# A change to a kernel

A Trainium2 kernel in Tile. Each change is traced through the code before it is run; then its result is given, and at the end why.

## The inputs

From the reference program:

~~~python
D_MODEL = 1024
BATCH = 1
SEQ = 1024
DEPTH = 1
CHUNK = 64
WIDTH_A = D_MODEL // 2
HEAD_DIM_A = 128
N_HEADS_A = WIDTH_A // HEAD_DIM_A
CONV_K = 4
WIDTH_B = D_MODEL - WIDTH_A
HEAD_DIM_B = 64
N_HEADS_B = WIDTH_B // HEAD_DIM_B
IDX_HEADS = 8
IDX_DIM = 64
TOPK_KEYS_MAX = 256
Q_BLOCK = 128
REL_BUCKETS = 32
REL_MAX_DIST = 1024
N_EXPERTS = 32
TOP_K = 4
D_FF_EXPERT = 1024
SWIGLU_ALPHA = 1.702
SWIGLU_LIMIT = 7.0
MOE_BLOCK = 128
EPS = 1e-6
IN_SPLITS = (3 * WIDTH_A, WIDTH_A, N_HEADS_A, N_HEADS_A, 3 * WIDTH_B, IDX_HEADS * IDX_DIM, IDX_DIM, IDX_HEADS)
D_IN = 3 * WIDTH_A + WIDTH_A + 2 * N_HEADS_A + 3 * WIDTH_B + IDX_HEADS * IDX_DIM + IDX_DIM + IDX_HEADS
kernel_name = "hybrid_gdn_dsa_moe_block"
_drawn_inputs = setup_inputs
def setup_inputs(seed: int = 0) -> dict:
    key = jax.random.key(seed)
    ks = jax.random.split(key, 24)
    f32 = jnp.float32
    nrm = lambda k, shape, s: jax.random.normal(k, shape, f32) * s
    D = D_MODEL
    return {
        'x': nrm(ks[0], (BATCH, SEQ, D), 1.0),
        'c': nrm(ks[1], (BATCH, D), 1.0),
        'rel_bias': nrm(ks[2], (REL_BUCKETS, N_HEADS_B), 0.5),
        'mod_w': nrm(ks[3], (DEPTH, D, 6 * D), 0.5 * D ** -0.5),
        'mod_b': nrm(ks[4], (DEPTH, 6 * D), 0.02),
        'norm_mix_w': 1.0 + nrm(ks[5], (DEPTH, D), 0.02),
        'norm_ffn_w': 1.0 + nrm(ks[6], (DEPTH, D), 0.02),
        'w_in': nrm(ks[7], (DEPTH, D, D_IN), D ** -0.5),
        'conv_w': nrm(ks[8], (DEPTH, CONV_K, 3 * WIDTH_A), 0.5),
        'a_log': jnp.log(jax.random.uniform(ks[9], (DEPTH, N_HEADS_A), f32, 1.0, 16.0)),
        'dt_bias': nrm(ks[10], (DEPTH, N_HEADS_A), 0.1),
        'gdn_norm_w': 1.0 + nrm(ks[11], (DEPTH, HEAD_DIM_A), 0.02),
        'q_norm_w': 1.0 + nrm(ks[12], (DEPTH, HEAD_DIM_B), 0.02),
        'k_norm_w': 1.0 + nrm(ks[13], (DEPTH, HEAD_DIM_B), 0.02),
        'w_out': nrm(ks[14], (DEPTH, D, D), D ** -0.5),
        'router_w': nrm(ks[15], (DEPTH, D, N_EXPERTS), D ** -0.5),
        'router_b': nrm(ks[16], (DEPTH, N_EXPERTS), 0.01),
        'w1': nrm(ks[17], (DEPTH, N_EXPERTS, D, 2 * D_FF_EXPERT), D ** -0.5),
        'b1': nrm(ks[18], (DEPTH, N_EXPERTS, 2 * D_FF_EXPERT), 0.02),
        'w2': nrm(ks[19], (DEPTH, N_EXPERTS, D_FF_EXPERT, D), D_FF_EXPERT ** -0.5),
        'b2': nrm(ks[20], (DEPTH, N_EXPERTS, D), 0.02),
    }
def setup_inputs(seed=0):
    import zlib
    import numpy as np
    out = dict(_drawn_inputs(seed))
    spreads = {}
    factors = {'rel_bias': 3.423,
     'norm_mix_w': 5.654,
     'norm_ffn_w': 12.367,
     'a_log': 3.345,
     'dt_bias': 8.0,
     'gdn_norm_w': 8.0,
     'q_norm_w': 8.0,
     'k_norm_w': 8.0,
     'router_b': 27.218,
     'b1': 27.709,
     'b2': 64.0}
    for name, (base, spread) in spreads.items():
        noise = np.random.default_rng([zlib.crc32(name.encode()), seed]).standard_normal(out[name].shape)
        drawn = base * np.exp(spread * noise) if base else spread * noise
        out[name] = __import__('jax').numpy.asarray(drawn.astype(out[name].dtype))
    for name, factor in factors.items():
        out[name] = (out[name] * factor).astype(out[name].dtype)
    return out
~~~

## The kernel

This version passes the check below. Parts that the changes do not touch are left out, as marked.

~~~python
import math
from contextlib import ExitStack
import ml_dtypes
import numpy as np
import concourse.bass as bass
import concourse.tile as tile
from concourse import mybir
from concourse.masks import make_identity
F32 = mybir.dt.float32
F32R = mybir.dt.float32r
BF = mybir.dt.bfloat16
I32 = mybir.dt.int32
AF = mybir.ActivationFunctionType
ALU = mybir.AluOpType
AX = mybir.AxisListType
PSUM = bass.MemoryType.PSUM
DRAM = bass.MemoryType.DRAM
P = 128
T = 1024
D = 1024
NT = T // P
KD = D // P
NH_A = 4
NH_B = 8
NE = 32
# ... lines 26 to 29 left out
ALPHA = 1.702
ITER = 12
STOP = None
LAG2 = 2
# ... lines 34 to 43 stand in the diff
def prepare(x, c, rel_bias, mod_w, mod_b, norm_mix_w, norm_ffn_w, w_in, conv_w, a_log, dt_bias,
            gdn_norm_w, q_norm_w, k_norm_w, w_out, router_w, router_b, w1, b1, w2, b2):
    f = lambda t: np.ascontiguousarray(np.asarray(t))
    A = {}
    A['x'] = f(x).reshape(T, D)
# ... lines 49 to 93 left out
        same = (r >> (k + 1)) == (c >> (k + 1))
# ... lines 95 to 97 left out
def bcast_rows(ap, n, off=0, parts=P):
    return bass.AP(tensor=ap.tensor, offset=ap.offset + off, ap=[[0, parts], [1, n]])
def mix(*streams):
    st = [[iter(g), n, 0] for g, n in streams]
# ... lines 102 to 111 left out
    for _ in stream:
        pass
class K:
    def __init__(self, nc, tc, A, out, dbg):
        self.nc, self.tc, self.A, self.out, self.dbg = nc, tc, A, out, dbg
        self.es = ExitStack()
# ... lines 118 to 120 left out
    def build(self):
        nc, tc, A = self.nc, self.tc, self.A
        with ExitStack() as es:
            self.cp = cp = es.enter_context(tc.tile_pool(name="const", bufs=1))
            self.dr = es.enter_context(tc.tile_pool(name="dram", bufs=1, space=DRAM))
            self.ident = cp.tile([P, P], F32, name="ident")
# ... lines 127 to 134 left out
            self.dQK = dt("dQK", [8, P, T])
            self.dV = dt("dV", [T, 512])
            self.dM = dt("dM", [4, D])
# ... lines 138 to 144 stand in the diff
                    self.lin = self.mp.tile([P, NT, 32], F32, name="lin")
                    self.masks = [self.mp.tile([P, P * (i + 1)], BF, name=f"mask{i}") for i in range(NT)]
                    em.enter_context(self.phase1())
                    yp = es.enter_context(self.pool("yT"))
# ... lines 149 to 156 left out
    def pool(self, name, bufs=1, **kw):
        return self.tc.tile_pool(name=name, bufs=bufs, reuse_waits="tile", **kw)
    def split(self, raw, hi, lo):
        nc = self.nc
        nc.scalar.copy(hi, raw)
        nc.vector.tensor_tensor(lo, raw, hi, op=ALU.subtract)
    def mm3(self, ps, xh, xl, yh, yl, n=KD):
# ... lines 164 to 168 left out
    def phase1(self):
        nc, tc, A = self.nc, self.tc, self.A
        with ExitStack() as es:
# ... lines 172 to 200 left out
                ps = pmm.tile([P, 512], F32, name="mm")
# ... lines 202 to 223 left out
                r = raw.tile([P, KD, 256], F32, name="raw")
                nc.sync.dma_start(r[:, :, :n], src)
                wh = wp.tile([P, KD, 256], F32R, name="wh")
                wl = wp.tile([P, KD, 256], F32R, name="wl")
# ... lines 228 to 251 left out
                ps = pmm.tile([P, 512], F32, name="mm")
# ... lines 253 to 258 left out
                ps = pmm.tile([P, 512], F32, name="mm")
# ... lines 260 to 265 left out
            sm = kp.tile([P, T], F32, name="narrow")
# ... lines 267 to 269 left out
                    ps = pmm.tile([P, 512], F32, name="mm")
# ... lines 271 to 287 left out
            pl = pmm.tile([P, 512], F32, name="mm")
# ... lines 289 to 345 left out
                    ps = pmm.tile([P, 512], F32, name="mm")
# ... lines 347 to 350 left out
            def square(sq, u, *rest):
# ... lines 352 to 357 left out
                waiting.append((sh, sl) + rest)
# ... lines 359 to 479 left out
        nc.vector.tensor_scalar(v, ss, scale, EPS, op0=ALU.mult, op1=ALU.add)
        nc.vector.tensor_scalar(y, v.bitcast(I32), 1, None, op0=ALU.logical_shift_right)
# ... lines 482 to 500 left out
    def topk(self, sc, st):
        nc, tc = self.nc, self.tc
        NB = 6
        lo, mx, dl, mid, cnt, half, ex, up, need = (st.tile([P, NB], F32, name=n, bufs=1) for n in
                                                    ("lo", "mx", "dl", "mid", "cnt", "half", "ex", "up", "need"))
# ... lines 506 to 515 left out
        def count(b, at):
            nc.vector.tensor_scalar(one()[:, :P * (b + 1)], sc[b], at[:, b - 2:b - 1], 0.0, op0=ALU.is_ge, op1=ALU.add,
                                    accum_out=cnt[:, b - 2:b - 1])
# ... lines 519 to 584 left out
        nc.vector.tensor_reduce(exm, self.ex, axis=AX.X, op=ALU.max)
# ... lines 586 to 599 left out
        nc, tc, A = self.nc, self.tc, self.A
# ... lines 601 to 607 left out
                bank = lambda: self.pg.tile([P, 512], F32, name="mm")
# ... lines 609 to 624 left out
        nc, A = self.nc, self.A
# ... lines 626 to 646 left out
        nc.scalar.activation(e, t, AF.Exp, scale=-1.0)
# ... lines 648 to 650 left out
        same = gp.tile([P, NT, NH_A], I32, name="gsame")
        nc.vector.tensor_scalar(same, u, 0.0, None, op0=ALU.is_equal)
# ... lines 653 to 665 left out
        blk = gp.tile([P, P], F32, name="gblk")
# ... lines 667 to 671 left out
        self.blk = blk
        nc.gpsimd.affine_select(cum, blk, pattern=[[1, P]], compare_op=ALU.is_ge, fill=0.0, base=0, channel_multiplier=-1)
        nc.gpsimd.affine_select(one, blk, pattern=[[-1, P]], compare_op=ALU.is_gt, fill=0.0, base=0, channel_multiplier=1)
# ... lines 675 to 679 left out
        ps = psum.tile([P, 512], F32, name="mm")
# ... lines 681 to 688 left out
        pr = psum.tile([P, 512], F32, name="mm")
# ... lines 690 to 700 left out
        ps = psum.tile([P, 512], F32, name="mm")
# ... lines 702 to 722 left out
        nc.gpsimd.affine_select(self.id16, self.id16, pattern=[[1, 16], [-1, 16]], compare_op=ALU.not_equal, fill=1.0, base=0,
                                channel_multiplier=0)
    def turns(self, gp, name, shape, n, bufs):
        return (gp if n % bufs else self.ep).tile(shape, F32, name=f"{name}{n % bufs}", bufs=1)
    def gdn_pre(self, gp, n, d, bank):
        nc, ep = self.nc, self.ep
        h, half = divmod(n, 2)
# ... lines 730 to 732 left out
        if True:
# ... lines 734 to 789 left out
            WQ = self.turns(gp, "WQ", [P, 4, 2, P], n, 3)
# ... lines 791 to 794 left out
    def gdn_solve(self, gp, n, q):
        nc, A, pg = self.nc, self.A, self.pg
        (h, half), rr = divmod(n, 2), n % 2
        flat = lambda t: t.rearrange("p a b -> p (a b)")
        bank = lambda: pg.tile([P, 512], F32, name="mm")
# ... lines 800 to 807 left out
        src = self.dA[h, half]
# ... lines 809 to 823 left out
        if True:
# ... lines 825 to 845 left out
            U = big("U", 2)
# ... lines 847 to 860 left out
        h, half = divmod(n, 2)
        bank = lambda: pg.tile([P, 512], F32, name="mm")
# ... lines 863 to 898 left out
        h, half = divmod(n, 2)
# ... lines 900 to 912 left out
            ps = pg.tile([P, 512], F32, name="mm")
# ... lines 914 to 919 left out
        nc, A = self.nc, self.A
# ... lines 921 to 925 left out
        pair = self.pairs[j]
# ... lines 927 to 948 left out
        src = self.dT[2 * j + e]
        nc.sync.dma_start(Tb, bass.AP(tensor=src.tensor, offset=src.offset + 127, ap=[[TLEN - 1, P], [1, T]]))
        pair[e] = Sq, K2, Tb
        yield
    def dsa_values(self, dp, j):
        pair = self.pairs[j]
# ... lines 955 to 958 left out
    def dsa(self, dp):
# ... lines 960 to 962 left out
        behind = []
        turned = []
        blocks = [(h, b) for h in range(NH_B) for b in range(NT)]
# ... lines 966 to 968 left out
            L = dp.tile([P, T], F32, name="L", bufs=LAG + 2)
# ... lines 970 to 973 left out
        for at, (h, b) in enumerate(blocks + [(None, None)] * (LAG + LAG2)):
# ... lines 975 to 1000 left out
            if len(behind) == LAG or behind and h is None:
                pL = behind[0].pop("L")
                PT = []
                pb = behind[0]["b"]
                for j0 in range(0, pb + 1, 4):
                    nj = min(4, pb + 1 - j0)
                    ps = self.pt.tile([P, 512], F32, name="tr")
                    for t in range(nj):
                        nc.tensor.transpose(ps[:, t * P:(t + 1) * P], pL[:, (j0 + t) * P:(j0 + t + 1) * P], self.ident)
                    PT.append(dp.tile([P, 4, P], F32, name="PT", bufs=PTB))
# ... lines 1011 to 1013 left out
            if len(turned) > LAG2 or turned and h is None:
                PT, q = turned.pop(0)
                pj, pe, pb, pv, pyo, pr = (q[n] for n in ("j", "e", "b", "v", "yo", "r"))
                po = self.pt.tile([P, 512], F32, name="tr")
# ... lines 1018 to 1020 left out
                if pe == 1 and pb % 4 == 3:
                    ps = self.pt.tile([P, 512], F32, name="tr")
                    for t in range(4):
                        nc.tensor.transpose(ps[:, t * P:(t + 1) * P], pyo[:, pb - 3 + t].rearrange("p e d -> p (e d)"), self.ident)
                    nc.scalar.copy(self.yT[:, 4 + pj, P * (pb - 3):P * (pb + 1)], ps)
            if h is not None:
                behind.append(dict(j=j, e=e, b=b, v=v, yo=yo, L=L, r=mx[:, 4:5]))
# ... lines 1028 to 1047 stand in the diff
            pmm = es.enter_context(self.pool("p3mm", 2, space=PSUM))
            pbig = es.enter_context(self.pool("p3big", 2, space=PSUM))
            self.rings()
            wo = list(zip(self.hi, self.lo))
            wo += [tuple(hp.tile([P, 2, 512], F32R, name=f"{n}{i}") for n in ("wohi", "wolo")) for i in range(NW, 8)]
# ... lines 1053 to 1058 left out
            it32 = hp.tile([P, NE], F32, name="it32")
            nc.gpsimd.iota(it32, pattern=[[1, NE]], base=0, channel_multiplier=0, allow_small_or_imprecise_dtypes=True)
            before = hp.tile([P, P], BF, name="before")
            onesb = hp.tile([P, P], BF, name="onesb")
# ... lines 1063 to 1068 stand in the diff
                c = slice(i * P, (i + 1) * P)
                yh = st.tile([P, KD, P], F32R, name="yh")
                yl = st.tile([P, KD, P], F32R, name="yl")
                self.split(self.yT[:, :, c], yh, yl)
# ... lines 1073 to 1084 left out
            nf = st.tile([P, D], F32, name="x2", bufs=3)
# ... lines 1086 to 1088 left out
            self.g2b = g2b = self.wp.tile([P, D], F32, name="g2b")
# ... lines 1090 to 1092 left out
            c0 = hp.tile([P, NE], F32, name="c0")
# ... lines 1094 to 1099 left out
                pg = pmm.tile([P, 512], F32, name="x2T")
# ... lines 1101 to 1106 left out
                    pb = pmm.tile([P, 512], F32, name="x2T")
# ... lines 1108 to 1111 left out
            for i in range(NT):
# ... lines 1113 to 1120 left out
                if i == 0:
                    nc.scalar.dma_start(g2b, bcast_rows(self.dM, D, 3 * D))
                    b2f = st.tile([P, D], F32, name="x2", bufs=3)[:96]
# ... lines 1124 to 1128 left out
                    pc = pmm.tile([P, 512], F32, name="mm")
                    for k in range(KD):
                        nc.tensor.matmul(pc[:, :NE], cT[:, 0, k:k + 1].to_broadcast([P, P]), rw[:, k], start=(k == 0), stop=(k == KD - 1))
                    nc.vector.tensor_tensor(c0, c0, pc[:, :NE], op=ALU.add)
                    rws = hp.tile([P, KD, NE], F32, name="rws")
                    nc.gpsimd.tensor_tensor(rws, rw, cT[:, 1, :, None].to_broadcast([P, KD, NE]), op=ALU.mult)
# ... lines 1135 to 1141 stand in the diff
                top = ExitStack()
                if i == NT - 1:
                    top.enter_context(tc.high_priority(200))
                x2 = st.tile([P, D], F32, name="x2", bufs=3)
                hT = st.tile([P, KD, P], F32, name="hT2", bufs=1)
                for q in range(2):
# ... lines 1148 to 1150 left out
                    pt = pmm.tile([P, 512], F32, name="x2T")
# ... lines 1152 to 1168 left out
                pl = pmm.tile([P, 512], F32, name="mm")
# ... lines 1170 to 1175 left out
                i8 = st.tile([P, 8], mybir.dt.uint32, name="ri8")
                nc.vector.max(m8, lg)
# ... lines 1178 to 1184 stand in the diff
                nc.vector.tensor_reduce(M, E4.rearrange("p k n -> p n k"), axis=AX.X, op=ALU.add)
                Mb = st.tile([P, NE], BF, name="rMb")
                nc.vector.tensor_copy(Mb, M)
                pp_ = pmm.tile([P, 512], F32, name="mm")
                nc.tensor.matmul(pp_[:, :NE], before, Mb, start=True, stop=False)
                nc.tensor.matmul(pp_[:, :NE], onesb, mtot, start=False, stop=True)
                mt = st.tile([P, NE], BF, name="mtot2")
                nc.vector.tensor_tensor(mt, mtot, Mb, op=ALU.add)
                mtot = mt
# ... lines 1194 to 1223 stand in the diff
    def rings(self):
        wp = self.wp
        self.lo = [wp.tile([P, 2, 512], F32R, name=f"lo{i}") for i in range(2)]
        self.raw = [wp.tile([P, 4, 512], F32, name=f"raw{i}") for i in range(4)]
        self.hi = [wp.tile([P, 2, 512], F32R, name=f"hi{i}") for i in range(NW)]
        self.lo += [wp.tile([P, 2, 512], F32R, name=f"lo{i}") for i in range(2, NW)]
# ... lines 1230 to 1233 left out
    def moe_consts(self, st):
        nc, A, wp = self.nc, self.A, self.wp
        nc.gpsimd.tensor_scalar(self.g2b, self.g2b, 1.0 / ALPHA, None, op0=ALU.mult)
        self.bias = wp.tile([P, 1024], F32R, name="bias")
        self.sel = wp.tile([P, 2, NE], F32R, name="sel")
        for c in range(4):
            b = st.tile([P, 256], F32, name="braw", bufs=1)
            s = slice(256 * c, 256 * c + 256)
            for r in range(4):
                c0 = 1024 * (r // 2) + 256 * c
# ... lines 1244 to 1248 left out
        sel = st.tile([P, 2, NE], F32, name="selr", bufs=1)
# ... lines 1250 to 1253 left out
        self.c7 = wp.tile([P, 2], F32, name="c7")
        nc.gpsimd.memset(self.c7[:, 0:1], 7.0)
        nc.gpsimd.memset(self.c7[:, 1:2], 7.0 * ALPHA)
    def split_ring(self, g):
# ... lines 1258 to 1403 stand in the diff
            pt = self.ptr.tile([P, 512], F32, name="tr")
            for k in range(4):
                nc.tensor.transpose(pt[:, k * P:(k + 1) * P], xg[:, (4 * q + k) * P:(4 * q + k + 1) * P], self.ident)
            p4 = pt.rearrange("p (a b) -> p a b", a=4)
            nc.scalar.copy(xT[:, 0, 4 * q:4 * q + 4], p4)
            nc.vector.tensor_tensor(xT[:, 1, 4 * q:4 * q + 4], p4, xT[:, 0, 4 * q:4 * q + 4], op=ALU.subtract)
    def transpose_half(self, xg, xT):
        nc = self.nc
        pt = self.ptr.tile([P, 512], F32, name="tr")
        for k in range(KD):
            nc.tensor.transpose(pt[:, k * 64:(k + 1) * 64], xg[0:64, k * P:(k + 1) * P], self.ident[0:64, 0:64])
# ... lines 1415 to 1508 stand in the diff
    import concourse.tile as _tile
    from concourse import mybir as _mybir
# ... lines 1511 to 1521 left out
~~~

## The check

Each version is built for the chip and then run in the instruction-level simulator with its race detector on. The run must end, and the outputs must be finite and agree with the reference within bounds. A version can fail by a data race, a semaphore race, a deadlock, NaN or inf, wrong values, a read of memory that it has not written, or a refusal by the build. The simulator fills memory that was never written with NaN and refuses most reads of bytes that still belong to an earlier tile. Tile gives a tile its slot at its first write; tiles of one tag take their slots in the order in which the code first writes them, while other ready work may be reordered; a deadlock over slots is found when the kernel is built. The race detector takes semaphore waits and drains, with what follows from them, as order. Queue order serves between TensorE's matmuls and transposes, except in the row-tile case below; on another engine it does not order a compute instruction's write after an earlier compute instruction's read, whatever the distance. It also counts as data races, when nothing orders them, two engines on one PSUM bank and 32-partition quadrant, reads included; two matmuls from different row tiles of one tiling mode into one bank and quadrant; and two Pool instructions in which different Q7 cores both read or both write the same 16 partitions, the cores being counted from each operand's start partition. A wait on an engine's compute instruction covers its earlier compute instructions. Most reads of SBUF or PSUM bytes last written under another tensor's name are refused, padding included.

## Change 1, to the kernel above

~~~diff
--- before.py
+++ after.py
@@ -34,10 +34,9 @@
 PTB = 5
 LAG = 1
 ROWS = T + P
-NI = 4
 NS = 12
 KEEP = 1
-NR, NW, LOOK = 10, 5, 4
+NR, NW, LOOK = 10, 7, 5
 def col_order():
     qkv_a, z, b, a, qkv_b, qi, ki, wi = np.split(np.arange(4176), np.cumsum([1536, 512, 4, 4, 1536, 512, 64]))
     return qkv_a, z, b, a, qkv_b, qi, ki, wi
@@ -138,7 +137,8 @@
             self.dS = dt("dS", [24, T])
             self.dRQ = dt("dRQ", [24, T])
             self.dGC = dt("dGC", [NH_A, T])
-            self.dH = dt("dH", [ROWS, D])
+            self.dH = dt("dH", [T, D])
+            self.dL = dt("dL", [P * NE * 8, 2], I32)
             if True:
                 with ExitStack() as em:
                     self.mp = em.enter_context(self.pool("mixc", side="right"))
@@ -1028,20 +1028,9 @@
             yield
     def phase3(self):
         nc, tc, A, pp = self.nc, self.tc, self.A, self.pp
-        self.posm = pp.tile([P, NT, NE], F32, name="posm")
-        self.R = R = pp.tile([P, NT, NE, 6], BF, name="R")
-        self.slot = pp.tile([P, 256], BF, name="slot")
-        self.pidx = pp.tile([P, 2], F32, name="pidx")
         self.cnt = pp.tile([P, NE], I32, name="cnt")
-        self.ga = [[pp.tile([P, 1], F32, name=f"ga{b}{i}") for i in range(NI)] for b in range(2)]
-        self.ix = [[pp.tile([P, 1], I32, name=f"ix{b}{i}") for i in range(NI)] for b in range(2)]
-        nc.gpsimd.iota(self.slot, pattern=[[1, 256]], base=0, channel_multiplier=0, allow_small_or_imprecise_dtypes=True)
-        nc.gpsimd.iota(self.pidx[:, 0:1], pattern=[[0, 1]], base=T, channel_multiplier=1, allow_small_or_imprecise_dtypes=True)
-        nc.gpsimd.iota(self.pidx[:, 1:2], pattern=[[0, 1]], base=0, channel_multiplier=-1, allow_small_or_imprecise_dtypes=True)
-        nc.gpsimd.memset(R[:, :, :, 2], 1.0)
-        for i in range(NT):
-            nc.gpsimd.memset(R[:, i, :, 0], float(i * P - T))
-            nc.gpsimd.iota(R[:, i, :, 1], pattern=[[0, NE]], base=0, channel_multiplier=1, allow_small_or_imprecise_dtypes=True)
+        self.ga0 = pp.tile([P, 1], F32, name="ga0")
+        self.ix0 = pp.tile([P, 1], I32, name="ix0")
         with ExitStack() as es:
             hp = es.enter_context(self.pool("p3h", 1))
             st = es.enter_context(self.pool("p3s", 2))
@@ -1063,6 +1052,23 @@
             nc.gpsimd.memset(onesb, 1.0)
             nc.gpsimd.affine_select(before, onesb, pattern=[[1, P]], compare_op=ALU.is_gt, fill=0.0, base=0, channel_multiplier=-1)
             oh0 = hp.tile([P, NT, P], BF, name="oh0")
+            pos0 = hp.tile([P, NT], F32, name="pos0")
+            R0 = hp.tile([P, NT, 6], BF, name="R0")
+            slot = hp.tile([P, P], BF, name="slot")
+            pidx = hp.tile([P, 2], F32, name="pidx")
+            tok = hp.tile([P, NT], I32, name="tok")
+            nc.gpsimd.iota(slot, pattern=[[1, P]], base=0, channel_multiplier=0, allow_small_or_imprecise_dtypes=True)
+            nc.gpsimd.iota(pidx[:, 0:1], pattern=[[0, 1]], base=T, channel_multiplier=1, allow_small_or_imprecise_dtypes=True)
+            nc.gpsimd.iota(pidx[:, 1:2], pattern=[[0, 1]], base=0, channel_multiplier=-1, allow_small_or_imprecise_dtypes=True)
+            nc.gpsimd.iota(tok, pattern=[[P, NT]], base=0, channel_multiplier=1)
+            nc.gpsimd.memset(R0[:, :, 2], 1.0)
+            for i in range(NT):
+                nc.gpsimd.memset(R0[:, i, 0:1], float(i * P - T))
+                nc.gpsimd.iota(R0[:, i, 1:2], pattern=[[0, 1]], base=0, channel_multiplier=1, allow_small_or_imprecise_dtypes=True)
+            free = st.tile([P, D], F32, name="x2", bufs=3).bitcast(I32)[:, 0:16 * NE].rearrange("p (e c) -> p e c", c=2)
+            nc.gpsimd.iota(free[:, :, 0], pattern=[[0, NE * 8]], base=T, channel_multiplier=1)
+            nc.gpsimd.memset(free[:, :, 1], 0)
+            nc.gpsimd.dma_start(self.dL.rearrange("(p e) c -> p e c", p=P), free)
             mtot = hp.tile([P, NE], BF, name="mtot")
             nc.gpsimd.memset(mtot, 0.0)
             def project(i):
@@ -1135,7 +1141,6 @@
                 if i == 2:
                     zrow = st.tile([P, D], F32, name="x2", bufs=3)
                     nc.gpsimd.memset(zrow, 0.0)
-                    nc.gpsimd.dma_start(self.dH[T:ROWS], zrow)
                     nc.gpsimd.dma_start(self.out[T:ROWS], zrow)
                 if i == 3:
                     self.moe_consts(st)
@@ -1178,7 +1183,7 @@
                 nc.vector.max_index(i8, m8, lg)
                 f8 = st.tile([P, 4], F32, name="rf8")
                 nc.vector.tensor_copy(f8, i8[:, 0:4])
-                E4 = st.tile([P, 4, NE], F32, name="rE4", bufs=1)
+                E4 = st.tile([P, 4, NE], F32, name="rE4", bufs=2)
                 nc.vector.tensor_tensor(E4, it32[:, None, :].to_broadcast([P, 4, NE]), f8[:, :, None].to_broadcast([P, 4, NE]),
                                         op=ALU.is_equal)
                 M = st.tile([P, NE], F32, name="rM", bufs=1)
@@ -1194,30 +1199,54 @@
                 gt = st.tile([P, 6], F32, name="rgt")
                 nc.vector.tensor_scalar(gt[:, 4:5], m8[:, 0:1], -1.0, None, op0=ALU.mult)
                 nc.scalar.activation(gt[:, 0:4], m8[:, 0:4], AF.Exp, bias=gt[:, 4:5], accum_out=gt[:, 5:6])
-                E = st.tile([P, NE], F32, name="rE", bufs=1)
-                nc.vector.scalar_tensor_tensor(E, pp_[:, :NE], 1.0, M, op0=ALU.add, op1=ALU.mult)
-                nc.vector.tensor_scalar(self.posm[:, i], E, -1.0, None, op0=ALU.add)
-                self.placed = nc.vector.tensor_scalar(oh0[:, i], self.slot[:, :P], self.posm[:, i, 0:1], None, op0=ALU.is_equal)
+                E = st.tile([P, 1], F32, name="rE", bufs=1)
+                nc.vector.scalar_tensor_tensor(E, pp_[:, 0:1], 1.0, M[:, 0:1], op0=ALU.add, op1=ALU.mult)
+                nc.vector.tensor_scalar(pos0[:, i:i + 1], E, -1.0, None, op0=ALU.add)
+                self.placed = nc.vector.tensor_scalar(oh0[:, i], slot, pos0[:, i:i + 1], None, op0=ALU.is_equal)
                 nc.vector.reciprocal(gt[:, 5:6], gt[:, 5:6])
-                nc.vector.tensor_scalar(gt[:, 0:4], gt[:, 0:4], gt[:, 5:6], None, op0=ALU.mult)
-                nc.vector.tensor_tensor(E4, E4, gt[:, 0:4, None].to_broadcast([P, 4, NE]), op=ALU.mult)
+                pair = st.tile([P, 4, 2], I32, name="pair", bufs=3)
+                gates = pair.bitcast(F32)[:, :, 1]
+                nc.vector.tensor_scalar(gates, gt[:, 0:4], gt[:, 5:6], None, op0=ALU.mult)
+                Eg = st.tile([P, 4, NE], F32, name="rE4", bufs=2)
+                nc.vector.tensor_tensor(Eg, E4, gates[:, :, None].to_broadcast([P, 4, NE]), op=ALU.mult)
                 G3 = st.tile([P, 3, NE], F32, name="rG", bufs=3)
-                G = G3[:, 0]
-                nc.vector.tensor_reduce(G, E4.rearrange("p k n -> p n k"), axis=AX.X, op=ALU.add)
+                nc.vector.tensor_reduce(G3[:, 0], Eg.rearrange("p k n -> p n k"), axis=AX.X, op=ALU.add)
+                rest = st.tile([P, 1], F32, name="rest", bufs=1)
+                G = G3[:, 0, 0:1]
+                for k in range(3):
+                    nc.vector.tensor_copy(R0[:, i, 3 + k:4 + k], G)
+                    if k < 2:
+                        nc.vector.tensor_tensor(rest, G, R0[:, i, 3 + k:4 + k], op=ALU.subtract)
+                        G = rest
+                nc.vector.tensor_copy(pair[:, :, 0], tok[:, i:i + 1].to_broadcast([P, 4]))
+                pos = st.tile([P, 2, 4], F32, name="rpos", bufs=1)
+                high = st.tile([P, 4], I32, name="rhigh", bufs=1)
+                dest = st.tile([P, 4], I32, name="rdest", bufs=3)
+                nc.vector.tensor_tensor(E4, E4, pp_[:, None, :NE].to_broadcast([P, 4, NE]), op=ALU.mult)
+                nc.vector.tensor_reduce(pos[:, 0], E4, axis=AX.X, op=ALU.add)
+                nc.vector.tensor_copy(high, pos[:, 0])
+                nc.vector.tensor_scalar(high, high, 7, None, op0=ALU.logical_shift_right)
+                nc.vector.tensor_scalar(f8, f8, 8.0, None, op0=ALU.mult)
+                nc.vector.scalar_tensor_tensor(pos[:, 1], pos[:, 0], 256.0, f8, op0=ALU.mult, op1=ALU.add)
+                nc.vector.scalar_tensor_tensor(dest, high, -32767.0, pos[:, 1], op0=ALU.mult, op1=ALU.add)
                 nc.vector.tensor_copy(G3[:, 1:3], G3[:, 0:1].to_broadcast([P, 2, NE]))
-                rest = st.tile([P, NE], F32, name="rest", bufs=1)
-                for k in range(3):
-                    nc.vector.tensor_copy(R[:, i, :, 3 + k], G)
-                    if k < 2:
-                        nc.vector.tensor_tensor(rest, G, R[:, i, :, 3 + k], op=ALU.subtract)
-                        G = rest
+                def enter(pair=pair, dest=dest):
+                    for k in range(4):
+                        nc.gpsimd.indirect_dma_start(out=self.dL[:, :], out_offset=bass.IndirectOffsetOnAxis(ap=dest[:, k:k + 1], axis=0),
+                                                     in_=pair[:, k], in_offset=None)
+                if i < NT - 1:
+                    enter()
                 behind.append((i, x2, G3))
             pc = pmm.tile([P, 512], F32, name="x2T")
             nc.tensor.matmul(pc[:, :NE], onesb, mtot, start=True, stop=True)
             nc.vector.tensor_copy(self.cnt, pc[:, :NE])
             self.dump('cnt', lambda d: d[:, :], self.cnt)
             self.st = st
-            self.slots(self.posm[:, :, 0], R[:, :, 0], [(self.ga[0][0], self.ix[0][0])], oh0=oh0, eng=nc.vector, pool=(pmm, "x2T"))
+            self.slots(oh0, R0, pidx, pmm)
+            self.xg = [pp.tile([P, D], F32, name="xg0")]
+            nc.vector.memset(self.xg[0], 0.0)
+            self.gather(self.xg[0], self.ix0)
+            enter()
             with tc.issue_after(self.found[0].ins), tc.issue_after(self.found[1].ins):
                 for t in behind:
                     finish(*t)
@@ -1258,146 +1287,145 @@
         self.split(self.raw[g // 2 % NR][:, 2 * (g % 2):2 * (g % 2) + 2], self.hi[g % NW], self.lo[g % NW])
     def phase4(self):
         nc, tc, A, pp = self.nc, self.tc, self.A, self.pp
+        ET = mybir.EngineType
         with ExitStack() as es:
             wp = es.enter_context(self.pool("moe_x"))
-            self.st = st = es.enter_context(self.pool("moe_s", 2))
-            self.pmm = es.enter_context(self.pool("moe_mm", 5, space=PSUM))
-            self.ptr = es.enter_context(self.pool("moe_tr", 3, space=PSUM))
+            self.st = st = es.enter_context(self.pool("moe_s", 1))
+            self.pb = [es.enter_context(self.pool(f"moe_m{b}", 3, space=PSUM)) for b in range(2)]
+            self.ptr = es.enter_context(self.pool("moe_tr", 2, space=PSUM))
             self.raw += [wp.tile([P, 4, 512], F32, name=f"raw{i}") for i in range(8, NR)]
             for g in range(8, NR):
                 fetched = self.fetch(g)
-            self.xg = [[wp.tile([P, D], F32, name=f"xg{b}{i}") for i in range(2 - b)] for b in range(2)]
-            self.xT = [wp.tile([P, 2, KD, P], F32R, name=f"xT{i}") for i in range(2)]
+            self.L = wp.tile([P, NE, 8, 2], I32, name="L")
+            nc.gpsimd.dma_start(self.L, self.dL.rearrange("(p e b) c -> p e b c", p=P, e=NE))
+            self.xT = wp.tile([P, 2, KD, P], F32R, name="xT")
             self.y0 = wp.tile([P, D], F32, name="y0")
+            self.xg.append(wp.tile([P, D], F32, name="xg1"))
+            nc.gpsimd.memset(self.xg[1], 0.0)
             self.selh = wp.tile([P, 2, P], F32R, name="selh")
             nc.gpsimd.memset(self.selh.bitcast(F32), 0.0)
+            cf = st.tile([P, NE], F32, name="cf")
+            pf = st.tile([P, NE], F32, name="pf")
+            path = wp.tile([P, NE], I32, name="path")
+            nc.vector.tensor_copy(cf, self.cnt)
+            nc.vector.tensor_scalar(pf, cf, P + 0.5, None, op0=ALU.is_ge)
+            nc.vector.tensor_scalar(cf, cf, P + 64.5, None, op0=ALU.is_ge)
+            nc.vector.tensor_tensor(path, pf, cf, op=ALU.add)
             def split(g):
                 if g < 2 * NE * NS:
                     self.split_ring(g)
                     if g % 2:
                         self.fetch(g // 2 + NR)
-            def first(e):
+            gates = self.L.bitcast(F32)
+            ix = lambda b, e: self.L[:, e, b, 0:1] if b or e else self.ix0
+            ga = lambda b, e: gates[:, e, b, 1:2] if b or e else self.ga0
+            def gather(b, e):
                 if e < NE:
-                    self.slots(self.posm[:, :, e], self.R[:, :, e], [(self.ga[b][e % NI], self.ix[b][e % NI]) for b in range(2)])
-                    self.gather(self.xg[0][e % 2], self.ix[0][e % NI])
-            counts = {}
-            def count(e):
-                if e not in counts:
-                    counts[e] = nc.values_load(self.cnt[0:1, e:e + 1], min_val=0, max_val=T)
-                return counts[e]
-            def more(e):
-                if e < NE:
-                    with tc.If(count(e) > P):
-                        self.gather(self.xg[1][0], self.ix[1][e % NI])
-            def turn(e):
-                if e < NE:
-                    self.transpose_x(self.xg[0][e % 2], self.xT[e % 2])
-            lists = lambda e: [(self.ga[b][e % NI], self.ix[b][e % NI]) for b in range(2)]
-            self.gather(self.xg[0][0], self.ix[0][0])
+                    self.gather(self.xg[b], ix(b, e))
+            def path_of(e):
+                return [nc.values_load(path[0:1, e:e + 1], engines=on, min_val=0, max_val=2)
+                        for on in ((ET.PE,), (ET.PE, ET.Activation, ET.DVE), (ET.Pool,))]
             with tc.issue_after(self.found[1].ins), tc.issue_after(fetched.ins):
                 for g in range(LOOK):
                     split(g)
-            turn(0)
-            with tc.If(count(0) > P):
-                self.slots(self.posm[:, :, 0], self.R[:, :, 0], lists(0)[1:], off=P, eng=nc.vector)
-                self.gather(self.xg[1][0], self.ix[1][0])
+            self.transpose_x(self.xg[0], self.xT)
+            gather(0, 1)
+            gather(1, 0)
+            paths = path_of(0)
             for e in range(NE):
-                v = count(e)
-                if e + 1 < NE:
-                    count(e + 1)
-                def ahead(c):
-                    if c == 2:
-                        first(e + 2)
-                    elif c == 0 and e == 0:
-                        first(1)
-                        more(1)
-                def body(second):
-                    blocks = [(P, self.xT[e % 2], self.ga[0][e % NI], self.ix[0][e % NI],
-                               lambda h: self.sel[:, h, e:e + 1].to_broadcast([P, P]), self.y0)]
-                    if second:
-                        xT = st.tile([P, 2, KD, P], F32R, name="xT1", bufs=1)
-                        if second == P:
-                            self.transpose_x(self.xg[1][0], xT)
-                            pick = blocks[0][4]
-                        else:
-                            xT = xT.rearrange("p a b c -> p (a b) c")[:, 0:KD]
-                            self.transpose_half(self.xg[1][0], xT)
-                            for h in range(2):
-                                nc.scalar.copy(self.selh[:, h, 0:64], self.sel[:, h, e:e + 1].to_broadcast([P, 64]))
-                            pick = lambda h: self.selh[:, h]
-                        blocks.append((second, xT, self.ga[1][e % NI], self.ix[1][e % NI], pick, st.tile([P, D], F32, name="y1", bufs=1)))
-                    if e:
-                        more(e + 1)
-                    self.expert(blocks, lambda g: (self.hi[(2 * e * NS + g) % NW], self.lo[(2 * e * NS + g) % NW]),
-                                lambda g: split(2 * e * NS + g + LOOK), ahead, lambda: turn(e + 1))
-                with tc.If(v > P) as some:
-                    with tc.If(v > P + 64) as many:
-                        body(P)
-                    with many.Else():
-                        body(64)
-                with some.Else():
-                    body(0)
-            cm = st.tile([P, 1], I32, name="cm", bufs=1)
-            cf = st.tile([P, NE], F32, name="cf", bufs=1)
+                alone, together, pool = paths
+                paths = path_of(e + 1) if e + 1 < NE else None
+                pick = lambda h: self.sel[:, h, e:e + 1].to_broadcast([P, P])
+                wt = lambda g: (self.hi[(2 * e * NS + g) % NW], self.lo[(2 * e * NS + g) % NW])
+                first = Block(self, 0, P, self.xg[0], self.xT, pick, ga(0, e), self.y0)
+                y1 = st.tile([P, D], F32, name="y1")
+                xT1 = st.tile([P, 2, KD, P], F32R, name="xT1")
+                both = Block(self, 1, P, self.xg[1], xT1, pick, ga(1, e), y1)
+                half = both.half(lambda h: self.selh[:, h])
+                for s in range(NS):
+                    for part in range(2):
+                        split(2 * (e * NS + s) + part + LOOK)
+                    if s == 2:
+                        gather(1, e + 1)
+                    if s == 10 and e + 1 < NE:
+                        self.transpose_x(self.xg[0], self.xT)
+                        gather(0, e + 2)
+                    first.room(s)
+                    both.room(s)
+                    half.same(both)
+                    first.piece(s, wt)
+                    first.behind(s)
+                    value = together if s in (0, 1, 3, 5, 7, 9, 11) else alone
+                    with tc.If(value > 0):
+                        with tc.If(value > 1) as many:
+                            if s == 0:
+                                self.transpose_x(self.xg[1], xT1)
+                            both.piece(s, wt)
+                            both.behind(s)
+                        with many.Else():
+                            if s == 0:
+                                self.transpose_half(self.xg[1], half.X)
+                                for h in range(2):
+                                    nc.scalar.copy(self.selh[:, h, 0:64], self.sel[:, h, e:e + 1].to_broadcast([P, 64]))
+                            half.piece(s, wt)
+                            half.behind(s)
+                self.add_rows(self.y0, ix(0, e), P)
+                with tc.If(pool > 0):
+                    self.add_rows(y1, ix(1, e), P)
+            cm = st.tile([P, 1], I32, name="cm")
+            cf = st.tile([P, NE], F32, name="cf")
             nc.vector.tensor_copy(cf, self.cnt)
             nc.vector.tensor_reduce(cf[:, 0:1], cf, axis=AX.X, op=ALU.max)
             nc.vector.tensor_copy(cm, cf[:, 0:1])
             vm = nc.values_load(cm[0:1, 0:1], min_val=0, max_val=T)
-            pcol = st.tile([P, NT], F32, name="pcol", bufs=1)
-            rcol = st.tile([P, NT, 6], BF, name="rcol", bufs=1)
-            bcol = st.tile([P, 2], F32R, name="bcol", bufs=1)
-            ccol = st.tile([P, 1], I32, name="ccol", bufs=1)
+            bcol = st.tile([P, 2], F32R, name="bcol")
+            ccol = st.tile([P, 1], I32, name="ccol")
+            lcol = st.tile([P, 8, 2], I32, name="lcol")
             with tc.If(vm > 2 * P):
                 with tc.For_i(0, NE, 1) as e:
                     nc.vector.tensor_copy(ccol, self.cnt[:, bass.ds(e, 1)])
-                    nc.vector.tensor_copy(pcol, self.posm[:, :, bass.ds(e, 1)].rearrange("p a b -> p (a b)"))
-                    nc.vector.tensor_copy(rcol, self.R[:, :, bass.ds(e, 1), :].rearrange("p a b c -> p a (b c)"))
+                    nc.vector.tensor_copy(lcol, self.L[:, bass.ds(e, 1)].rearrange("p a b c -> p (a b) c"))
                     nc.vector.tensor_copy(bcol, self.sel.bitcast(F32)[:, :, bass.ds(e, 1)].rearrange("p a b -> p (a b)"))
                     v = nc.values_load(ccol[0:1, 0:1], min_val=0, max_val=T)
                     for b in range(2, NT):
                         with tc.If(v > b * P):
-                            nc.vector.tensor_scalar(pcol, pcol, -float(2 * P if b == 2 else P), None, op0=ALU.add)
-                            ga, ix, xg, xT = self.ga[0][0], self.ix[0][0], self.xg[0][0], self.xT[0]
-                            self.slots(pcol, rcol, [(ga, ix)])
-                            self.gather(xg, ix)
-                            self.transpose_x(xg, xT)
+                            self.gather(self.xg[0], lcol[:, b, 0:1])
+                            self.transpose_x(self.xg[0], self.xT)
                             def load(g):
                                 s = g // 2
-                                if g % 2 == 0:
-                                    src = A['w1'][bass.ds(e, 1), s] if s < 8 else A['w2'][bass.ds(e, 1), s - 8]
-                                    nc.sync.dma_start(self.raw[s % NR], src.rearrange("o p k c -> p (o k) c"))
-                                self.split_ring(g)
+                                if g < 2 * NS:
+                                    if g % 2 == 0:
+                                        src = A['w1'][bass.ds(e, 1), s] if s < 8 else A['w2'][bass.ds(e, 1), s - 8]
+                                        nc.sync.dma_start(self.raw[s % NR], src.rearrange("o p k c -> p (o k) c"))
+                                    self.split_ring(g)
                             for g in range(LOOK):
                                 load(g)
-                            self.expert([(P, xT, ga, ix, lambda h: bcol[:, h:h + 1].to_broadcast([P, P]), self.y0)],
-                                        lambda g: (self.hi[g % NW], self.lo[g % NW]),
-                                        lambda g: load(g + LOOK) if g + LOOK < 2 * NS else None, lambda c: None, lambda: None)
-    def slots(self, posm, R, out, off=0, oh0=None, eng=None, pool=None):
+                            blk = Block(self, 0, P, self.xg[0], self.xT, lambda h: bcol[:, h:h + 1].to_broadcast([P, P]),
+                                        lcol.bitcast(F32)[:, b, 1:2], self.y0)
+                            for s in range(NS):
+                                for part in range(2):
+                                    load(2 * s + part + LOOK)
+                                blk.room(s)
+                                blk.piece(s, lambda g: (self.hi[g % NW], self.lo[g % NW]))
+                                blk.behind(s)
+                            self.add_rows(self.y0, lcol[:, b, 0:1], P)
+    def slots(self, oh, R, pidx, pool):
         nc, st = self.nc, self.st
-        eng = eng or nc.gpsimd
-        nb = len(out)
-        pool, name = pool or (self.ptr, "tr")
-        po = [pool.tile([P, 512], F32, name=name) for _ in out]
+        po = pool.tile([P, 512], F32, name="x2T")
         for i in range(NT):
-            if oh0 is None:
-                oh = st.tile([P, 2 * P], BF, name="oh", bufs=NT)
-                eng.tensor_scalar(oh[:, :nb * P], self.slot[:, off:off + nb * P], posm[:, i:i + 1], None, op0=ALU.is_equal)
-            else:
-                oh = oh0[:, i]
-            for b in range(nb):
-                mm = nc.tensor.matmul(po[b][:, 0:6], oh[:, b * P:(b + 1) * P], R[:, i], start=(i == 0), stop=(i == NT - 1))
-        s6 = st.tile([P, 2, 8], F32, name="s6")
-        for b in range(nb):
-            nc.scalar.copy(s6[:, b, 0:6], po[b][:, 0:6])
-        for b, (ga, ix) in enumerate(out):
-            t = s6[:, b]
-            eng.tensor_scalar(t[:, 6:7], t[:, 2:3], self.pidx[:, 1:2], self.pidx[:, 0:1], op0=ALU.mult, op1=ALU.add)
-            eng.tensor_scalar(ix, t[:, 0:1], t[:, 1:2], t[:, 6:7], op0=ALU.add, op1=ALU.add)
-            last = eng.tensor_scalar(ga, t[:, 3:4], t[:, 4:5], t[:, 5:6], op0=ALU.add, op1=ALU.add)
+            mm = nc.tensor.matmul(po[:, 0:6], oh[:, i], R[:, i], start=(i == 0), stop=(i == NT - 1))
+        t = st.tile([P, 8], F32, name="s6")
+        nc.scalar.copy(t[:, 0:6], po[:, 0:6])
+        nc.vector.tensor_scalar(t[:, 6:7], t[:, 2:3], pidx[:, 1:2], pidx[:, 0:1], op0=ALU.mult, op1=ALU.add)
+        nc.vector.tensor_scalar(self.ix0, t[:, 0:1], t[:, 1:2], t[:, 6:7], op0=ALU.add, op1=ALU.add)
+        last = nc.vector.tensor_scalar(self.ga0, t[:, 3:4], t[:, 4:5], t[:, 5:6], op0=ALU.add, op1=ALU.add)
         self.found = mm, last
     def gather(self, xg, ix):
         self.nc.gpsimd.indirect_dma_start(out=xg, out_offset=None, in_=self.dH[:, :],
-                                          in_offset=bass.IndirectOffsetOnAxis(ap=ix[:, :1], axis=0))
+                                          in_offset=bass.IndirectOffsetOnAxis(ap=ix, axis=0), bounds_check=T - 1, oob_is_err=False)
+    def add_rows(self, y, ix, z):
+        self.nc.gpsimd.indirect_dma_start(out=self.out[:, :], out_offset=bass.IndirectOffsetOnAxis(ap=ix[:z], axis=0),
+                                          in_=y[:z], in_offset=None, compute_op=ALU.add)
     def transpose_x(self, xg, xT):
         nc = self.nc
         for q in range(2):
@@ -1415,94 +1443,100 @@
         p8 = pt.rearrange("p (a b) -> p a b", a=KD)
         nc.scalar.copy(xT[:, :, 0:64], p8)
         nc.vector.tensor_tensor(xT[:, :, 64:128], p8, xT[:, :, 0:64], op=ALU.subtract)
-    def expert(self, blocks, wt, step, ahead, tail):
-        nc, st = self.nc, self.st
-        nb = range(len(blocks))
-        size = [b[0] for b in blocks]
-        act = {}
-        aT = [st.tile([P, 2, KD, P], F32R, name=f"aT{b}", bufs=1) for b in nb]
-        aT = [t if size[b] == P else t.rearrange("p a b c -> p (a b) c")[:, 0:KD] for b, t in enumerate(aT)]
-        def mms(b, ps, X, s, quarter, first, last):
-            wh, wl = wt(s)
-            mm = lambda l, r, start, stop: nc.tensor.matmul(ps, l, r, start=start, stop=stop, skip_group_check=True)
+class Block:
+    def __init__(self, k, b, z, xg, X, pick, ga, y):
+        self.k, self.b, self.z, self.X, self.pick, self.ga, self.y = k, b, z, X, pick, ga, y
+        self.ps, self.acts = None, {}
+        self.aT = k.st.tile([P, 2, KD, P], F32R, name=f"aT{b}")
+    def half(self, pick):
+        h = object.__new__(Block)
+        h.__dict__.update(self.__dict__)
+        narrow = lambda t: t.rearrange("p a b c -> p (a b) c")[:, 0:KD]
+        h.z, h.X, h.aT, h.pick = 64, narrow(self.X), narrow(self.aT), pick
+        return h
+    def same(self, other):
+        self.ps, self.acts = other.ps, other.acts
+    def room(self, s):
+        k = self.k
+        bank = lambda: k.pb[self.b].tile([P, 512], F32, name=f"m{self.b}")
+        if s < 8 and s % 2 == 0:
+            self.ps = bank()
+        elif s < 8:
+            self.acts[s // 2] = k.st.tile([P, 256], F32, name=f"act{self.b}", bufs=2)
+        elif s == 8:
+            self.ps = [bank()]
+        elif s == 9:
+            self.ps = self.ps + [bank()]
+    def piece(self, s, wt):
+        nc, z = self.k.nc, self.z
+        if s < 8:
+            ps, X, h = self.ps, self.X, s % 2
+            if h == 0:
+                c0 = 512 * (s // 2)
+                nc.tensor.matmul(ps, self.pick(c0 // 1024), self.k.bias[:, c0 % 1024:c0 % 1024 + 512], start=True, stop=False,
+                                 skip_group_check=True)
+            first = False
+        else:
+            ps, X, h = self.ps[s % 2], self.aT, (s - 8) // 2
+            first = h == 0
+        mm = lambda l, r, start, stop: nc.tensor.matmul(ps, l, r, start=start, stop=stop, skip_group_check=True)
+        for part in range(2):
+            wh, wl = wt(2 * s + part)
             for j in range(2):
-                k = 2 * quarter + j
-                begin, end = first and j == 0, last and j == 1
-                if size[b] == P:
+                k = 4 * h + 2 * part + j
+                begin, end = first and part == 0 and j == 0, h == 1 and part == 1 and j == 1
+                if z == P:
                     mm(X[:, 0, k], wh[:, j], begin, False)
                     mm(X[:, 0, k], wl[:, j], False, False)
                     mm(X[:, 1, k], wh[:, j], False, end)
                 else:
                     mm(X[:, k], wh[:, j], begin, False)
                     mm(X[:, k], wl[:, j], False, end)
-        def bank(b, c0):
-            ps = self.pmm.tile([P, 512], F32, name="mm")
-            h, c0 = divmod(c0, 1024)
-            nc.tensor.matmul(ps, blocks[b][4](h), self.bias[:, c0:c0 + 512], start=True, stop=False, skip_group_check=True)
+    def behind(self, s):
+        if s in (1, 3, 5, 7):
+            self.act(s // 2)
+        if s in (5, 7):
+            self.turn((s - 5) // 2)
+        if s == 9:
+            self.turn(2)
+            self.turn(3)
+        if s == 11 or s == 10 and self.b == 0:
+            for q in range(2):
+                if self.b or q == s - 10:
+                    self.result(q)
+    def whole(self, ps):
+        k = self.k
+        if self.z == P:
             return ps
-        def whole(b, ps):
-            if size[b] == P:
-                return ps
-            u = st.tile([64, 512], F32, name="uh", bufs=1)
-            nc.scalar.copy(u, ps[64:128])
-            nc.vector.tensor_tensor(u, ps[0:64], u, op=ALU.add)
-            return u
-        def act_T(c):
-            for b in nb:
-                z = size[b]
-                pt = self.ptr.tile([P, 512], F32, name="tr")
-                for k in range(2):
-                    nc.tensor.transpose(pt[:, k * z:(k + 1) * z], act[c, b][:z, k * P:(k + 1) * P], self.ident[:z, :z])
-                p2 = pt[:, 0:2 * z].rearrange("p (a b) -> p a b", a=2)
-                k = slice(2 * c, 2 * c + 2)
-                hi, lo = (aT[b][:, 0, k], aT[b][:, 1, k]) if z == P else (aT[b][:, k, 0:64], aT[b][:, k, 64:128])
-                nc.scalar.copy(hi, p2)
-                nc.vector.tensor_tensor(lo, p2, hi, op=ALU.subtract)
-        for c in range(4):
-            ps = [bank(b, 512 * c) for b in nb]
-            for quarter in range(4):
-                step(4 * c + quarter)
-                for b in nb:
-                    mms(b, ps[b], blocks[b][1], 4 * c + quarter, quarter, False, quarter == 3)
-                if quarter == 1 and c > 1:
-                    act_T(c - 2)
-            for b in nb:
-                z = size[b]
-                u = whole(b, ps[b])
-                ug, ul = u[:, 0:256], u[:, 256:512]
-                a = st.tile([P, 256], F32, name=f"act{b}", bufs=2)
-                r = a[:z]
-                nc.scalar.activation(r, ug, AF.Relu, bias=self.c7[:z, 0:1], scale=-1.0)
-                nc.scalar.activation(r, r, AF.Silu, bias=self.c7[:z, 1:2], scale=-ALPHA)
-                nc.vector.tensor_scalar(ul, ul, 7.0, -7.0, op0=ALU.min, op1=ALU.max)
-                nc.vector.scalar_tensor_tensor(r, ul, 1.0, r, op0=ALU.add, op1=ALU.mult)
-                act[c, b] = a
-            ahead(c)
-        y = [b[5] for b in blocks]
-        ps = {}
-        for half in range(2):
-            for q in range(2):
-                s = 8 + 2 * half + q
-                if half == 0:
-                    ps[q] = [self.pmm.tile([P, 512], F32, name="mm") for b in nb]
-                for part in range(2):
-                    step(2 * s + part)
-                    for b in nb:
-                        mms(b, ps[q][b], aT[b], 2 * s + part, 2 * half + part, half + part == 0, half + part == 2)
-                if half == 1:
-                    for b in nb:
-                        z = size[b]
-                        c = slice(512 * q, 512 * q + 512)
-                        nc.vector.scalar_tensor_tensor(y[b][:z, c], whole(b, ps[q][b])[:z], blocks[b][2][:z], self.g2b[:z, c],
-                                                       op0=ALU.mult, op1=ALU.mult)
-                if s < 10:
-                    act_T(s - 6)
-                if s == 9:
-                    tail()
-        for b in nb:
-            z = size[b]
-            nc.gpsimd.indirect_dma_start(out=self.out[:, :], out_offset=bass.IndirectOffsetOnAxis(ap=blocks[b][3][:z, :1], axis=0),
-                                         in_=y[b][:z], in_offset=None, compute_op=ALU.add)
+        u = k.st.tile([64, 512], F32, name="uh")
+        k.nc.scalar.copy(u, ps[64:128])
+        k.nc.vector.tensor_tensor(u, ps[0:64], u, op=ALU.add)
+        return u
+    def act(self, c):
+        k, z = self.k, self.z
+        nc = k.nc
+        u = self.whole(self.ps)
+        ug, ul = u[:, 0:256], u[:, 256:512]
+        r = self.acts[c][:z]
+        nc.scalar.activation(r, ug, AF.Relu, bias=k.c7[:z, 0:1], scale=-1.0)
+        nc.scalar.activation(r, r, AF.Silu, bias=k.c7[:z, 1:2], scale=-ALPHA)
+        nc.vector.tensor_scalar(ul, ul, 7.0, -7.0, op0=ALU.min, op1=ALU.max)
+        nc.vector.scalar_tensor_tensor(r, ul, 1.0, r, op0=ALU.add, op1=ALU.mult)
+    def turn(self, c):
+        k, z, aT = self.k, self.z, self.aT
+        nc = k.nc
+        pt = k.ptr.tile([P, 512], F32, name="tr")
+        for j in range(2):
+            nc.tensor.transpose(pt[:, j * z:(j + 1) * z], self.acts[c][:z, j * P:(j + 1) * P], k.ident[:z, :z])
+        p2 = pt[:, 0:2 * z].rearrange("p (a b) -> p a b", a=2)
+        j = slice(2 * c, 2 * c + 2)
+        hi, lo = (aT[:, 0, j], aT[:, 1, j]) if z == P else (aT[:, j, 0:64], aT[:, j, 64:128])
+        nc.scalar.copy(hi, p2)
+        nc.vector.tensor_tensor(lo, p2, hi, op=ALU.subtract)
+    def result(self, q):
+        k, z = self.k, self.z
+        c = slice(512 * q, 512 * q + 512)
+        k.nc.vector.scalar_tensor_tensor(self.y[:z, c], self.whole(self.ps[q])[:z], self.ga[:z], k.g2b[:z, c], op0=ALU.mult, op1=ALU.mult)
 def kernel(**inputs):
     import numpy as _np
     import concourse.bacc as _bacc
~~~

### Trace

1. Hunks in order.
- Constants: `NI` goes; `NW` 5→7, `LOOK` 4→5 (rings `hi`, `lo`).
- `dH` shrinks to `[T, D]`; `dL` is new, `[32768, 2]` I32.
- `phase3` head: `posm`, `R`, `slot`, `pidx`, `ga`, `ix` leave `pp`; `ga0`, `ix0` enter.
- `pos0`, `R0`, `slot`, `pidx`, `tok` enter `hp`; `dL` is prefilled from an `x2` tile.
- The zero fill of `dH[T:ROWS]` goes.
- Tag `rE4` gets 2 bufs.
- Routing: `pair`, `Eg`, `rpos`, `rhigh`, `rdest`, four scatters into `dL` per tile; `xg0` and its first gather move to phase 3.
- `phase4`: PSUM pools 3+3+2; `L`, `path`; `moe_s` default bufs 1; twelve nested `If`s per expert; `add_rows`.
- `gather` gains `bounds_check=T - 1`.
- `expert` becomes `Block`, with tags `m0`, `m1`, `act0`, `act1` (bufs 2), `aT0`, `aT1`, `uh`.

2. Space. PSUM in phase 4 is 3+3+2 = 8 banks, the count that the Trainium skill's "PSUM — Partial Sum Buffer" gives per partition. SBUF in phase 4 gains 16 KiB of `hi`/`lo` and 2 KiB of `L`. It loses one `xT` (8), one `xg` (4), `oh` (4), `posm` and `R` (4) and `slot` (0.5): a net fall of about 2.5 KiB. In phase 3 `wo` is 8 pairs for either `NW`; `xg0` adds 4 KiB while `posm` and `R` free 4. The absolute total cannot be formed, since other pools are left out.

3. Weight ring. Does a split overwrite a slot in use? Step s splits g = 2s+5 and 2s+6, then reads 2s and 2s+1. For e=0, s=0: slots 5, 6 are written, 0, 1 read. For s=1: g=7, 8 go to slots 0, 1, last read in s=0; 2, 3 are read. Seven consecutive g take seven slots. The last trip asks for g=771, 772, which `if g < 2 * NE * NS` (768) drops. `fetch` is left out.

4. `dL` addressing. With pos = 128·high + low, `dest` = 256·pos + 8e − 32767·high = 256·low + 8e + high. That is row `(p e b)` of the view loaded into `L`. For pos=130, e=3: 33280+24−32767 = 537 = 256·2+24+1. The largest intermediate, 1023·256+248, is below 2^24. The prefill writes 128×256 rows of (T+p, 0), so every row of `dL` is written before `L` reads it. Within one scatter, tokens of one expert have different pos, so the indices are unique, as the Trainium skill's "DMA: Bandwidth & Descriptors" requires.

5. `rE4`. `E4` is read by the write of `Eg` and rewritten afterwards, so both are live together; 2 bufs hold them. `M` and `gates` are written before their reads.

6. Gathers. Empty places carry index T+p, past the shortened `dH`; `bounds_check=T - 1, oob_is_err=False` covers that, and both `xg` tiles are memset first. `gather(1, e + 1)` at s=2 follows the s=0 transpose of `xg[1]`. The transpose into `self.xT` at s=10 follows its last matmul read at s=7. These are fixed tiles, so Tile's dependencies order them.

7. `alone` is loaded on PE only. It guards s = 2, 4, 6, 8, 10. There `piece` issues matmuls only, and `behind` does nothing for b=1: s=10 needs `self.b == 0`. The engines match the bodies.

8. PSUM tags. `m1` tiles come at s = 0, 2, 4, 6, 8, 9. The first four are last read by `act` in the next step's `If`, and the last two at s=11. Never more than three are held; `m0` has the same pattern.

9. Tag `act0`, 2 slots. `room` makes `acts[0..3]` at s = 1, 3, 5, 7. `behind(5)` calls `self.act(2)` before `self.turn(0)`; the old code ran `act_T(c - 2)` first. At s=5 both slots hold `acts[0]` and `acts[1]`. For `first` this stands outside any `If`. `turn(0)` needs only `acts[0]`, a `tr` bank and `aT0`, so it can be moved ahead of the waiting write and frees the slot.

10. Tag `act1`, 2 slots. `both.room(s)` makes the tile outside the `If`, and `half.same(both)` gives `half` the same dictionary. For e=0:
- s=1: `acts[0]` is written in the `If`, slot one.
- s=3: `acts[1]` is written, slot two.
- s=5: `both.act(2)`, inside `many`, is the first write of `acts[2]` and needs a slot.

Which slot can be free then? A tile's release depends on all its accessors. `acts[1]` is read by `turn(1)` in the `If` of s=7. `acts[0]` is read by `both.turn(0)` in `many` and also by `half.turn(0)` in `many.Else()`, both within the `If` of s=5. An `If` is scheduled as one unit, and its `Else` follows it. So moving `turn(0)` ahead inside `many` does not release `acts[0]`: the `Else` reader is still outstanding, and it lies behind the branch that waits for the slot. Three `act1` tiles are live across this block against `bufs=2`. The same holds at s=7 for `acts[3]`: `acts[1]` is read in that block and `acts[2]` at s=9, so it is again three. The cycle is in the traced program and does not depend on the counts.

11. `y1`. It is a new tile for each e, one slot. With 129 to 192 tokens, `path` is 1, and `half.result` writes `self.y[:z, c]` with z=64. Then `self.add_rows(y1, ix(1, e), P)` reads 128 partitions; the old code sent `y[b][:z]`. Partitions 64–127 are unwritten, or hold an earlier expert's `y1`. The mean count is 4096/32 = 128, so some expert very probably falls in that range. This read is met only in the simulator run.

12. Overflow loop. `lcol` is copied from `L` as I32 on VectorE, gate bits included. The Trainium skill's "VectorE: DVE Perf Modes" says integer operands are converted and are exact only below 2^24. If that held for this I32-to-I32 copy, which is a doubt and not shown here, the gates would lose low bits, a relative error near 2^-17 at worst, and only when `vm > 2 * P`. Its `Block` has no inner `If` around `behind`, so step 9 applies there.

13. Weighing. Step 10 is a slot cycle on `act1` at e=0, s=5, present for any data and found when the kernel is built, so it should come before any run. Step 11 is a stale or unwritten read of `y1[64:128]`, very likely on this data but later; it would be the failure if the build got past step 10. Step 12 is minor. The forecast is a deadlock over slots.

Verdict before the run: it deadlocks (chance of passing: 4 in 100).

### Result

The version deadlocked.

~~~text
DeadlockException: Deadlock detected!
Tile act1_10906 (needed by I-10928, BassTileConditionalBlock from kernel.py::1359) is waiting for a slot of tag 'act1' (without tag= or offset=, a tile's tag is its name) of pool 'moe_s' (bufs=2); all of that tag's slots are held by act1_10703, act1_10806.
Tile act0_11020 (needed by I-11034, InstActivation from kernel.py::1521) is waiting for a slot of tag 'act0' (without tag= or offset=, a tile's tag is its name) of pool 'moe_s' (bufs=2); all of that tag's slots are held by act0_10805, act0_10905.
If the tiles on a line above must be live at the same time, raise bufs= for their tag or give some of them another tag.
  line 1552, in kernel: with _tile.TileContext(nc) as tc:
~~~

## Trying a fix

Step 10: `act1_10906` is `acts[2]`, needed by block I-10928; `act1_10703` and `act1_10806` hold both slots. That block alone can free the first, so three slots are required. `act0_11020` is `acts[3]`; turning before acting returns its slot. Step 11's 128-row read needs branching too.

~~~diff
--- before.py
+++ after.py
@@ -1372,5 +1372,8 @@
                 self.add_rows(self.y0, ix(0, e), P)
                 with tc.If(pool > 0):
-                    self.add_rows(y1, ix(1, e), P)
+                    with tc.If(pool > 1) as full:
+                        self.add_rows(y1, ix(1, e), P)
+                    with full.Else():
+                        self.add_rows(y1, ix(1, e), 64)
             cm = st.tile([P, 1], I32, name="cm")
             cf = st.tile([P, NE], F32, name="cf")
@@ -1463,5 +1466,5 @@
             self.ps = bank()
         elif s < 8:
-            self.acts[s // 2] = k.st.tile([P, 256], F32, name=f"act{self.b}", bufs=2)
+            self.acts[s // 2] = k.st.tile([P, 256], F32, name=f"act{self.b}", bufs=2 + self.b)
         elif s == 8:
             self.ps = [bank()]
@@ -1494,8 +1497,8 @@
                     mm(X[:, k], wl[:, j], False, end)
     def behind(self, s):
+        if s in (5, 7):
+            self.turn((s - 5) // 2)
         if s in (1, 3, 5, 7):
             self.act(s // 2)
-        if s in (5, 7):
-            self.turn((s - 5) // 2)
         if s == 9:
             self.turn(2)
~~~

With three `act1` slots, the block at s=5 can begin; its end frees `acts[0]` for s=7. `act0` keeps two slots, since each turn now precedes the write that needs its slot. The half path sends only its 64 written rows. The third slot costs 1 KiB per partition, within step 2's estimated fall of 2.5 KiB. A race or another slot cycle behind the nested blocks may still show, so passing is only somewhat likelier than not. Chance of passing: 57 in 100.

The patched version passed the check.

The run confirms the patch as a whole; it was not run on a chip. It cures the fault and gives up 1 KiB per partition. No hunk ran alone, so neither the reorder nor the `y1` branch is proven needed. "so three slots are required" holds only with the turns where they stand: with `turn(0)`, `turn(1)` and `turn(2)` at s=3, 5 and 7, no block would count more than two. Moving `turn(0)` alone would leave three at s=7. "needs branching" is too strong: rows written beforehand would serve. The `lcol` copy of gate bits remains open.

## Why change 1 failed

Here the slot for `acts[2]`, which is first written in the `If`, must be free before the conditional block starts, since the message names the `BassTileConditionalBlock` itself as what needs the slot. The last read of `acts[0]` in the same block therefore comes too late, in whatever order the block's lines stand. The earlier kernel also had two slots, but it made its tiles within one branch and called `act_T(c - 2)` before making the next.

On a chip. The build stops while the instructions are being ordered, so no program exists and nothing reaches a chip.

The trace in hindsight. Step 10 decided it. It explained the cycle through the `Else` reader; the message is more direct, since the conditional block itself needs the slot. Step 9 did not follow `act0` to s=7, where the second line of the message likely stands. That wait may only follow from the first: `turn(1)` needs a `tr` tile, and the `tr` tiles of the blocked s=5 block come before it in the code. Step 11 was never run by itself: the patched version also branches the `y1` send. Step 12 stays open, with its lines unchanged in the patched version. Step 2 had no absolute total, and step 3 rested on the left-out `fetch`; the patched version passed with both as they were, plus 1 KiB.

To carry over. When tiles of one tag are made outside a run of `tc.If` blocks and used inside them, count for each block every tile that it touches and every tile written earlier that later code still reads, and compare that count with `bufs`. For a tile written before a block, a last read inside the block frees no slot for a first write in the same block; tiles used only inside the block, as in the earlier kernel, can take turns there.
